# A change to a kernel

A Trainium2 kernel in Tile. Each change is traced through the code before it is run; then its result is given, and at the end why.

## The reference

~~~python
import jax, jax.numpy as jnp
from jax import lax
import numpy as np
D_MODEL = 2048
BATCH = 1
SEQ = 256
DEPTH = 1
GRID_W = 64
GM_GROUPS = 8
GM_HEAD = 128
GM_WIDTH = GM_GROUPS * GM_HEAD
CHUNK = 128
NA_HEADS = 16
NA_HEAD_DIM = 64
NA_WIDTH = NA_HEADS * NA_HEAD_DIM
NA_KR = 8
NA_KC = 16
N_BRANCH = 2
IN_COLS = 2 * GM_WIDTH + 3 * NA_WIDTH + N_BRANCH * D_MODEL
D_FF = 5504
CONV_W = 3
RMS_EPS = 1e-6
LN_EPS = 1e-5
NEG_INF = -1e30
kernel_name = "hybrid_gmlp_natten_convffn_encoder"
def rms_norm(x, g):
    xf = x.astype(jnp.float32)
    y = xf * lax.rsqrt(jnp.mean(xf * xf, axis=-1, keepdims=True) + RMS_EPS)
    return (y * g.astype(jnp.float32)).astype(x.dtype)
def gmlp_branch(uv, ln_g, ln_b, w_s, b_s):
    b, t, _ = uv.shape
    uv = jax.nn.gelu(uv)
    u, v = jnp.split(uv, 2, axis=-1)
    vf = v.astype(jnp.float32)
    mu = jnp.mean(vf, axis=-1, keepdims=True)
    var = jnp.mean(jnp.square(vf - mu), axis=-1, keepdims=True)
    v = ((vf - mu) * lax.rsqrt(var + LN_EPS) * ln_g.astype(jnp.float32)
         + ln_b.astype(jnp.float32)).astype(u.dtype)
    v = v.reshape(b, t // CHUNK, CHUNK, GM_GROUPS, GM_HEAD)
    mixed = jnp.einsum('gpq,bnqgc->bnpgc', w_s, v) + b_s.T[None, None, :, :, None]
    return u * mixed.reshape(b, t, GM_WIDTH)
def neighbourhood_attn(q, k, v, rpb):
    b, t, _ = q.shape
    rows = t // GRID_W
    kr = min(NA_KR, rows)
    def to_grid(z):
        return z.reshape(b, rows, GRID_W, NA_HEADS, NA_HEAD_DIM).transpose(0, 3, 1, 2, 4)
    qg, kg, vg = to_grid(q), to_grid(k), to_grid(v)
    r = jnp.arange(rows)
    row_start = jnp.clip(r - kr // 2, 0, rows - kr)
    row_idx = row_start[:, None] + jnp.arange(kr)[None, :]
    k_blk = kg[:, :, row_idx]
    v_blk = vg[:, :, row_idx]
    c = jnp.arange(GRID_W)
    col_start = jnp.clip(c - NA_KC // 2, 0, GRID_W - NA_KC)
    in_win = (c[None, :] >= col_start[:, None]) & (c[None, :] < col_start[:, None] + NA_KC)
    dr_i = (row_idx - r[:, None]) + (NA_KR - 1)
    dc_i = jnp.clip(c[None, :] - c[:, None], -(NA_KC - 1), NA_KC - 1) + (NA_KC - 1)
    bias = rpb.astype(jnp.float32)[:, dr_i[:, None, :, None], dc_i[None, :, None, :]]
    bias = jnp.where(in_win[None, None, :, None, :], bias, NEG_INF)
    scale = NA_HEAD_DIM ** -0.5
    s = jnp.einsum('bhrcd,bhrikd->bhrcik', qg.astype(jnp.float32),
                   k_blk.astype(jnp.float32)) * scale + bias[None]
    p = jax.nn.softmax(s.reshape(b, NA_HEADS, rows, GRID_W, kr * GRID_W), axis=-1)
    p = p.reshape(b, NA_HEADS, rows, GRID_W, kr, GRID_W)
    o = jnp.einsum('bhrcik,bhrikd->bhrcd', p, v_blk.astype(jnp.float32))
    return o.transpose(0, 2, 3, 1, 4).reshape(b, t, NA_WIDTH).astype(q.dtype)
def mixer_block(x, g_norm, w_in, ln_g, ln_b, w_s, b_s, rpb, w_branch, w_out):
    h = rms_norm(x, g_norm)
    proj = h @ w_in
    uv, qkv, gates = jnp.split(proj, [2 * GM_WIDTH, 2 * GM_WIDTH + 3 * NA_WIDTH], axis=-1)
    q, k, v = jnp.split(qkv, 3, axis=-1)
    y_a = gmlp_branch(uv, ln_g, ln_b, w_s, b_s)
    y_b = neighbourhood_attn(q, k, v, rpb)
    g_a, g_b = jnp.split(jax.nn.sigmoid(gates), 2, axis=-1)
    merged = g_a * (y_a @ w_branch[:GM_WIDTH]) + g_b * (y_b @ w_branch[GM_WIDTH:])
    return x + merged @ w_out
def conv_ffn(x, g_norm, w_up, conv_k, conv_b, w_down):
    h = rms_norm(x, g_norm)
    up = h @ w_up
    t = up.shape[1]
    pad = jnp.pad(up, ((0, 0), (1, 1), (0, 0)))
    up = (pad[:, :t] * conv_k[0] + pad[:, 1:t + 1] * conv_k[1]
          + pad[:, 2:t + 2] * conv_k[2] + conv_b)
    gate, val = jnp.split(up, 2, axis=-1)
    return x + (jax.nn.silu(gate) * val) @ w_down
def setup_inputs(seed: int = 0) -> dict:
    key = jax.random.key(seed)
    ks = jax.random.split(key, 17)
    f32 = jnp.float32
    n = lambda k, s: jax.random.normal(k, s, f32)
    return {
        "x": n(ks[0], (BATCH, SEQ, D_MODEL)),
        "norm_mix": 1.0 + 0.1 * n(ks[1], (DEPTH, D_MODEL)),
        "w_in": n(ks[2], (DEPTH, D_MODEL, IN_COLS)) * D_MODEL ** -0.5,
        "gm_ln_g": 1.0 + 0.1 * n(ks[3], (DEPTH, GM_WIDTH)),
        "gm_ln_b": 0.01 * n(ks[4], (DEPTH, GM_WIDTH)),
        "gm_w_s": n(ks[5], (DEPTH, GM_GROUPS, CHUNK, CHUNK)) * CHUNK ** -0.5,
        "gm_b_s": 1.0 + 0.1 * n(ks[6], (DEPTH, GM_GROUPS, CHUNK)),
        "na_rpb": 0.5 * n(ks[7], (DEPTH, NA_HEADS, 2 * NA_KR - 1, 2 * NA_KC - 1)),
        "w_branch": n(ks[8], (DEPTH, GM_WIDTH + NA_WIDTH, D_MODEL)) * GM_WIDTH ** -0.5,
        "w_out": n(ks[9], (DEPTH, D_MODEL, D_MODEL)) * D_MODEL ** -0.5,
        "norm_ffn": 1.0 + 0.1 * n(ks[10], (DEPTH, D_MODEL)),
        "w_up": n(ks[11], (DEPTH, D_MODEL, 2 * D_FF)) * D_MODEL ** -0.5,
        "conv_k": n(ks[12], (DEPTH, CONV_W, 2 * D_FF)) * CONV_W ** -0.5,
        "conv_b": 0.01 * n(ks[13], (DEPTH, 2 * D_FF)),
        "w_down": n(ks[14], (DEPTH, D_FF, D_MODEL)) * D_FF ** -0.5,
        "norm_final": 1.0 + 0.1 * n(ks[15], (D_MODEL,)),
    }
def reference(x, norm_mix, w_in, gm_ln_g, gm_ln_b, gm_w_s, gm_b_s, na_rpb, w_branch, w_out,
              norm_ffn, w_up, conv_k, conv_b, w_down, norm_final):
    for l in range(DEPTH):
        x = mixer_block(x, norm_mix[l], w_in[l], gm_ln_g[l], gm_ln_b[l], gm_w_s[l], gm_b_s[l],
                        na_rpb[l], w_branch[l], w_out[l])
        x = conv_ffn(x, norm_ffn[l], w_up[l], conv_k[l], conv_b[l], w_down[l])
    return rms_norm(x, norm_final)
_drawn_inputs = setup_inputs
def setup_inputs(seed=0):
    import zlib
    import numpy as np
    out = dict(_drawn_inputs(seed))
    spreads = {}
    factors = {'gm_ln_b': 8.0, 'conv_b': 8.0}
    for name, (base, spread) in spreads.items():
        noise = np.random.default_rng([zlib.crc32(name.encode()), seed]).standard_normal(out[name].shape)
        drawn = base * np.exp(spread * noise) if base else spread * noise
        out[name] = __import__('jax').numpy.asarray(drawn.astype(out[name].dtype))
    for name, factor in factors.items():
        out[name] = (out[name] * factor).astype(out[name].dtype)
    return out
~~~

## The kernel

This version passes the check below. Parts that the changes do not touch are left out, as marked.

~~~python
from contextlib import ExitStack
import concourse.bass as bass
import concourse.tile as tile
from concourse import mybir
from concourse._compat import with_exitstack
from concourse.masks import make_identity
F32 = mybir.dt.float32
BF16 = mybir.dt.bfloat16
F32R = mybir.dt.float32r
AF = mybir.ActivationFunctionType
OP = mybir.AluOpType
AX = mybir.AxisListType
PSUM = bass.MemoryType.PSUM
T = 256
D = 2048
NT = T // 128
KD = D // 128
# ... lines 18 to 20 left out
NAW = 1024
# ... lines 22 to 24 left out
U0, V0, Q0, K0, VA0, GA0, GB0 = 0, 1024, 2048, 3072, 4096, 5120, 7168
RPB_R, RPB_C = 15, 31
NEG = -1e30
ROWS = T // 64
NBLK = 4
# ... lines 30 to 32 left out
HPG = 4
# ... lines 34 to 36 left out
LOAD_AHEAD = 5
SPLIT_AHEAD = 3
WAKE = 9
V_QUADS, V_ORDER = ((5,), (0, 1, 6, 7, 8, 9, 10, 11, 12, 13, 2, 3, 4, 5, 14, 15))
VA_QUADS, VA_ORDER = ((2, 4, 6), (6, 7, 0, 1, 2, 3, 10, 11, 4, 5, 14, 15, 12, 13, 8, 9))
X_TURN = ((0, 0), (3, 1), (4, 2), (5, 3), (1, 4), (2, 5), (6, 6), (7, 9))
SPLIT_TO = (2, 4, 4, 7, 8, 8, 11, 12, 12)
STATS_AT, NORM_AT, LN_AT, LATE_AT, ATTN_AT = ((7, 8, 10, 11, 13, 14, 15, 16), 17, 31, 33, 2)
# ... lines 45 to 60 stand in the diff
PAD = 16
DOWN_PAIRS = (3, 5, 6, 7, 9, 10, 11, 13, 14, 15, 17, 18, 19)
DOWN_QUADS = (DOWN_PAIRS, (2, 4, 5, 6, 8, 9, 10, 12, 13, 14, 16, 17, 18))
DOWN_SPLIT = (6, 10, 14, 18)
DOWN_JOBS = ((1, 3), (5, 7), (9, 11), (13, 17))
FIN_AT = 36
@with_exitstack
def trunk_kernel(ctx, tc, x, x_t, vecs, w_in, ln_g, ln_b, w_st, b_s, rpb, w_branch, w_out, w_up, w_down,
# ... lines 69 to 71 left out
    def pool(name, side="left", bufs=1, space=None):
        kw = {} if space is None else {"space": space}
        st = ExitStack()
        p = st.enter_context(tc.tile_pool(name=name, bufs=bufs, side=side, reuse_waits="tile", **kw))
        return p, st
# ... lines 77 to 84 left out
    hpool = keep("hT")
    turns, turns_st = pool("turns")
    turns = {"p": turns}
    ypool, y_st = pool("yT", "right")
# ... lines 89 to 92 left out
    def plan(src, row0, nk, blocks):
        first = len(pieces)
        for k in range(0, nk, 2):
            pieces.append((src, row0 + k * 128, min(2, nk - k), blocks, 128 * src.shape[-1]))
        return first
    def plan_wide(src, row0, order, c0):
        first = len(pieces)
        for k in order:
            pieces.append((src, row0 + k * 128, 2, (c0, 512, 1, 0), 512))
        return first
    raw, split_t = {}, {}
# ... lines 104 to 106 left out
    def load_to(n):
        while n_loaded[0] < min(n, len(pieces)):
# ... lines 109 to 113 left out
            src, r0, kn, (c0, cn, nb, cs), step = pieces[i]
# ... lines 115 to 117 left out
            ld = src.shape[-1]
            if i == 0:
                for k in range(kn):
                    nc.sync.dma_start(w[:, k, :cn], src[r0:r0 + 128, c0 + k * step:c0 + k * step + cn])
            elif nb == 1:
                nc.sync.dma_start(
                    w[:, :kn, :cn],
                    bass.AP(tensor=src.tensor, offset=src.offset + r0 * ld + c0,
                            ap=[[ld, 128], [step, kn], [1, cn]]))
            else:
                for b in range(nb):
                    nc.sync.dma_start(
                        w[:, :kn, b * cn:(b + 1) * cn],
                        bass.AP(tensor=src.tensor, offset=src.offset + r0 * ld + c0 + b * cs,
                                ap=[[ld, 128], [step, kn], [1, cn]]))
            raw[i] = w
            if i in whole:
                whole[i] = w
    def split_to(n):
        while n_split[0] < min(n, len(pieces)):
            i = n_split[0]
            n_split[0] += 1
            src, r0, kn, (c0, cn, nb, cs), step = pieces[i]
# ... lines 141 to 161 left out
    def at(i, f):
        tasks.setdefault(i, []).append(f)
# ... lines 164 to 176 left out
    def natural(src, row0, nk, c0, cn, acts, done):
        n0 = plan(src, row0, nk, (c0, cn, 1, 0))
        return ("nat", n0, nk, cn, acts, done)
    def stationary(src, row0, nk, c0, cn, nb, cs, acts, done):
        n0 = plan(src, row0, nk, (c0, cn, nb, cs))
        return ("ws", n0, nk, cn * nb, acts, done)
    def spread_products(g, ps, i, h, l):
        kind, n0, nk, m, acts, done = g
        k0 = 2 * (i - n0)
        def high(k):
            for b, p in enumerate(ps):
                nc.tensor.matmul(p, h[:, k - k0, b * 128:(b + 1) * 128], acts(k), start=k == 0, stop=k == nk - 1)
        def low(k):
            for b, p in enumerate(ps):
                nc.tensor.matmul(p[:, :T], l[:, k - k0, b * 128:(b + 1) * 128], acts(k)[:, 0, :],
                                 start=False, stop=False)
        last = k0 + 2 >= nk
        for k in range(k0, min(k0 + 2, nk)):
            if k < nk - 1:
                high(k)
            lows.append(lambda k=k: low(k))
        if len(lows) == 4 or last:
            while lows:
                lows.pop(0)()
        if last:
            high(nk - 1)
# ... lines 203 to 216 left out
    def run_group(g, by_block=0):
# ... lines 218 to 221 left out
        for i in range(n0, n1 - by_block):
            begin(i)
            h, l = split_t.pop(i)
            if ps is None:
                ps = [bank() for _ in range(nblk)]
# ... lines 227 to 240 left out
    def wide(src, row0, order, c0, acts, quads, room, done, sums=None, stored=None, split=None, late=False):
        n0 = plan_wide(src, row0, order, c0)
        boxes = {}
        for q in quads:
            i = n0 + 2 * q
            k = order[2 * q]
            units[i], units[i + 1] = 1, 2
            b = boxes[q] = {}
            ready = split[0].get(k // 2) if split else None
            if stored:
                b["acts"] = {}
                at(i - (ready[0] if ready else 4), lambda b=b, k=k: stored(k // 2, b["acts"]))
            else:
# ... lines 254 to 260 stand in the diff
            halves = late and q == quads[0]
            at(i - 3, lambda i=i, b=b, halves=halves: weight_sums(i, b, room, halves))
            if halves:
                at(i - 2, lambda b=b: b.pop("rest")())
            at(i - 2, lambda b=b: weight_sums_split(b, room))
        return ("wide", n0, order, acts, quads, boxes, done)
    def sum_acts_at(i, j, box, pair, room, name, early=False):
        at(i, lambda: act_sums(pair(), box, room, early))
        at(j, lambda: act_sums_split(box, room, name))
# ... lines 270 to 274 left out
    def act_blocks(w, a11, a21, a12, a22):
        s3, n1, p2, s4 = (w[:, n * 128:(n + 1) * 128] for n in range(4))
        nc.vector.tensor_sub(s3, a11, a21)
        nc.vector.tensor_sub(n1, a22, a21)
        nc.vector.tensor_add(p2, n1, a11)
        nc.vector.tensor_sub(s4, a12, p2)
    def act_sums(a, box, room, early):
        w = room("f", F32)
        f = w[:, 0].rearrange("p (k t) -> p k t", k=2)
        if early:
            for kk in range(2):
                nc.scalar.activation(f[:, kk], xr[:, 2 * a + kk], AF.Copy, scale=gmix[:, 2 * a + kk:2 * a + kk + 1])
        else:
            nc.vector.tensor_add(f, a[:, :, 0, :].bitcast(F32), a[:, :, 1, :].bitcast(F32))
        act_blocks(w[:, 1], *(f[:, k, t * 128:(t + 1) * 128] for k in range(2) for t in range(2)))
        box["w"] = w
    def turned_sums(q, box):
        f, w = mg["f", q], out_sums_room("f", F32)
        act_blocks(w[:, 1], *(f[:, n * 128:(n + 1) * 128] for n in range(4)))
        box["w"] = w
    def act_sums_split(box, room, name):
        w = box.pop("w")
        o = room(name, F32R)
        nc.scalar.activation(o[:, 0], w[:, 1], AF.Copy)
        nc.vector.tensor_sub(o[:, 1], w[:, 1], o[:, 0].bitcast(F32))
        box["s"], box["tile"] = sums_of(o), o
    def sums_of(o):
        return [(o[:, 0, n * 128:(n + 1) * 128], o[:, 1, n * 128:(n + 1) * 128]) for n in range(4)]
    def weight_sums(i, box, room, halves=False):
        r0, r1 = whole.pop(i), whole.pop(i + 1)
        t13, t24 = room("t13", F32), room("t24", F32)
        box["w"] = (t13, t24)
        def rest():
            nc.vector.tensor_add(t24[:, 1], t13[:, 0], r1[:, 1])
            nc.vector.tensor_add(t24[:, 0], r1[:, 0], t24[:, 1])
        nc.vector.tensor_add(t13[:, 0], r0[:, 0], r0[:, 1])
        nc.vector.tensor_add(t13[:, 1], r0[:, 1], r1[:, 1])
        if halves:
            box["rest"] = rest
        else:
            rest()
    def weight_sums_split(box, room):
        u = []
        for name, t in zip(("13", "24"), box.pop("w")):
            h, l = room("h" + name, F32R), room("l" + name, F32R)
            nc.scalar.activation(h, t, AF.Copy)
            nc.vector.tensor_sub(l, t, h.bitcast(F32))
            u.append((h, l))
        split_sums(box, u)
    def split_sums(box, u):
        box["t"] = {1: [x[:, 0] for x in u[0]], 3: [x[:, 1] for x in u[0]],
                    2: [x[:, 1] for x in u[1]], 4: [x[:, 0] for x in u[1]]}
    def run_wide(g, tail=0):
# ... lines 328 to 331 left out
        def first(t, c):
            new = (t, c) not in begun
            begun.add((t, c))
# ... lines 335 to 394 left out
    def load_x(c0, n):
        nc.sync.dma_start(xs[:, :, c0:c0 + n],
                          bass.AP(tensor=x.tensor, offset=x.offset + c0, ap=[[D, 128], [128 * D, NT], [1, n]]))
    def load_xt(k, n, queue=None):
        c = slice(KD + k * T if k else 0, KD + (k + n) * T)
        (queue or nc.sync).dma_start(xall[:, c], x_t[:, c])
# ... lines 401 to 416 left out
    def keep_awake(n):
        for _ in range(n):
            nc.tensor.matmul(wake, idle[:, :128], idle[:, :512], start=True, stop=True)
    keep_awake(WAKE)
    def root(name, ssum, n, eps):
        a, r, s = (const.tile([128, ssum.shape[-1]], F32, name=f"{name}_{c}") for c in "ars")
        nc.vector.tensor_scalar(a, ssum, 1.0 / n, float(eps), op0=OP.mult, op1=OP.add)
# ... lines 424 to 427 left out
    def inverse(a, r, s):
# ... lines 429 to 431 left out
        nc.vector.tensor_scalar(s, s, -0.5, 1.5, op0=OP.mult, op1=OP.add)
        nc.vector.tensor_mul(r, r, s)
        return r
    def bcast_cols(r):
# ... lines 436 to 440 left out
        nc.scalar.activation(rb, p[:, :T], AF.Copy)
        return rb
    def split_pair(p, dsts, gs):
        for kk in range(2):
            nc.scalar.activation(dsts[kk][:, 0, :], p[:, kk * T:(kk + 1) * T], AF.Copy,
                                 scale=1.0 if gs is None else gs[:, kk:kk + 1])
        for kk in range(2):
# ... lines 448 to 450 left out
            else:
                nc.vector.scalar_tensor_tensor(lo, v, gs[:, kk:kk + 1], hi, op0=OP.mult, op1=OP.subtract)
    def split_plain(p, dst):
        nc.scalar.activation(dst[:, 0, :], p, AF.Copy)
        nc.vector.tensor_sub(dst[:, 1, :], p, dst[:, 0, :].bitcast(F32))
    def new_pair(p, name):
        t = p.tile([128, 2, 2, T], F32R, name=name)
        pair_of[p, name] = t
        return [t[:, kk] for kk in range(2)]
    xT, pair_of = [], {}
    for c in range(KD // 2):
        xT += new_pair(hpool, f"h{c}")
    x_pairs = [pair_of[hpool, f"h{c}"] for c in range(KD // 2)]
    def x_split(k):
        a, g = xT[k], gmix[:, k:k + 1]
        if k:
            nc.scalar.activation(a[:, 0, :], xr[:, k], AF.Copy, scale=g)
        else:
            nc.vector.tensor_scalar(a[:, 0, :], xr[:, k], g, None, op0=OP.mult)
        nc.vector.scalar_tensor_tensor(a[:, 1, :], xr[:, k], g, a[:, 0, :].bitcast(F32), op0=OP.mult, op1=OP.subtract)
    def x_chunk(c):
        for k in (2 * c, 2 * c + 1):
            x_split(k)
    yT = []
    first_rooms = ("t13", "t24", "h13", "h24", "l13", "l24", "s0", "s1", "s2")
# ... lines 476 to 484 stand in the diff
    def post_sums(P, x, spare):
        p1, p5, p6, p7 = P
        (x11, x12), (x21, x22) = x
        nc.scalar.activation(x11, p1, AF.Copy)
        nc.vector.tensor_sub(spare, x11, p6)
        nc.vector.tensor_add(x12, p5, spare)
        nc.vector.tensor_add(x21, p7, spare)
        nc.vector.tensor_add(x22, p5, x21)
# ... lines 493 to 502 left out
    def ev_v(ps, i):
        add_sums(ps, gm_pool["v4"])
        su = gm_pool["sum"] = const.tile([128, NT], F32, name="vsum")
        def gelu(t):
            v = gm_pool["v"][t]
            nc.scalar.activation(v, v, AF.Gelu_apprx_tanh, scale=st1["r"][:, t:t + 1], accum_out=su[:, t:t + 1])
# ... lines 509 to 511 left out
    def ln_stats():
        i = cur[0]
        nm = const.tile([128, NT], F32, name="nmu")
        s2 = const.tile([128, NT], F32, name="vs2")
# ... lines 516 to 518 left out
        nc.vector.tensor_scalar(nm, su, -1.0 / GMW, None, op0=OP.mult)
        box = {}
# ... lines 521 to 524 left out
        def scale():
            nc.vector.tensor_add(s2, s4[:, :, 0], s4[:, :, 1])
            box["r"] = rstd("ln", s2, GMW, LN_EPS)
            nc.vector.tensor_mul(nr, nm, box["r"])
        def normal(t):
            v = gm_pool["v"][t]
            nc.scalar.activation(v, v, AF.Identity, scale=box["r"][:, t:t + 1], bias=nr[:, t:t + 1])
# ... lines 532 to 537 left out
        at(i + 2, scale)
# ... lines 539 to 556 left out
    def combine(ps):
        outs = []
        bs = []
        for p in ps:
            t = turns["p"].tile([128, T], F32, name="tb", bufs=3)
            nc.scalar.activation(t, p[:, T:], AF.Copy)
# ... lines 563 to 580 left out
    at_pool = {}
# ... lines 582 to 587 left out
    def ev_va(ps, i):
        add_sums(ps, at_pool["va4"])
        va = at_pool["va"]
        def scale():
            for t in range(NT):
                nc.scalar.activation(va[t], va[t], AF.Copy, scale=st1["r"][:, t:t + 1])
        def windows(r):
            for b in range(NBLK):
                c0 = (r % 2) * 64 + WIN0[b]
# ... lines 597 to 606 left out
    def ev_qk(j):
        def done(ps, i):
            a = combine(ps)
            rows_of = (slice(0, 64), slice(64, 128))
            def spread(b):
                A = at_pool["p"]
# ... lines 613 to 617 left out
                for s in range(2):
                    own, oth = rows_of[s], rows_of[1 - s]
                    qs = A.tile([128, T], F32R, name=f"qs{s}")
# ... lines 621 to 633 left out
    def bias_start(i, g):
        A = at_pool["p"]
        runs = []
        def load(b, r):
# ... lines 638 to 640 left out
            nc.gpsimd.dma_start(
                runs[t][half * 64 + r:half * 64 + 64:ROWS, :, :RUN],
                bass.AP(tensor=rpb.tensor,
                        offset=rpb.offset + (g * HPG * RPB_R + ROWS + r) * RPB_C + WIN0[b] - 16 * b,
                        ap=[[1, 16], [RPB_R * RPB_C, HPG], [1, RUN]]))
        def keep_window(b):
            t, half = divmod(b, 2)
            own = slice(half * 64, (half + 1) * 64)
            bias = at_pool["bias", g][own, t]
            low = {0: 7, NBLK - 1: 23}.get(b, 15)
            high = {0: 22, NBLK - 1: 38}.get(b, 30)
            sides = [(1, -4 * low, 0, 16 if b == NBLK - 1 else WIN), (-1, 4 * high + 3, 16 if b == 0 else 0, WIN)]
            if b == NBLK - 1:
                sides = sides[::-1]
            def select(dst, src, n, side):
                sign, base, k0, k1 = side
                nc.gpsimd.affine_select(out=dst[:, :, k0:k1], in_=src[:, :, k0:k1] if src is dst else src,
                                        pattern=[[0, n], [4 * sign, k1 - k0]], compare_op=OP.is_ge, fill=NEG,
                                        base=base + 4 * sign * k0, channel_multiplier=sign)
            for h in range(HPG):
                run = runs[t][own, h]
                select(bias[:, h].rearrange("p (i k) -> p i k", k=WIN),
                       bass.AP(tensor=run.tensor, offset=run.offset, ap=[run.ap[0], [RPB_C, ROWS], [1, WIN]]),
# ... lines 664 to 666 left out
        def mask(t):
            if t == 0:
                at_pool["bias", g] = A.tile([128, NT, HPG, 128], F32, name="bias")
# ... lines 670 to 675 left out
    def attend(hp, i):
        A = at_pool["p"]
        box = {}
        def scores():
            Q, K, KL = at_pool.pop(("qk", hp))
            pp = [bank() for _ in range(2)]
            for s in range(2):
                for t in range(NT):
                    o = pp[s][:, t * ROWS * UNION:(t + 1) * ROWS * UNION].rearrange("p (r c) -> p r c", r=ROWS)
                    c, k0 = slice(t * 128, (t + 1) * 128), WIN0[2 * t]
                    for n, k in enumerate((K[s], KL[s])):
                        nc.tensor.matmul(o, Q[s][:, c], k.rearrange("p (r c) -> p r c", r=ROWS)[:, :, k0:k0 + UNION],
                                         start=n == 0, stop=n == 1)
            sc = A.tile([128, 2, NT, 128], F32, name="sc", bufs=2)
            bias = at_pool["bias", 2 * hp // HPG]
            for s in range(2):
                for half in range(2):
                    own = slice(half * 64, (half + 1) * 64)
                    v = pp[s][own, :NT * ROWS * UNION].rearrange("p (t r c) -> p t r c", t=NT, c=UNION)
                    nc.vector.scalar_tensor_tensor(
                        sc[own, s].rearrange("p t (r c) -> p t r c", c=WIN), v[:, :, :, half * 8:half * 8 + WIN], 0.125,
                        bias[own, :, (2 * hp + s) % HPG].rearrange("p t (r c) -> p t r c", c=WIN),
                        op0=OP.mult, op1=OP.add)
            mx = const.tile([128, 2, NT], F32, name="mx", bufs=2)
            sm = const.tile([128, 2, NT], F32, name="sm", bufs=2)
            nc.vector.tensor_reduce(mx, sc, axis=AX.X, op=OP.max, negate=True)
            box.update(p=sc, mx=mx, sm=sm)
            if hp % 2 and hp < HEADS // 2 - 1:
                bias_start(cur[0] + 1, hp // 2 + 1)
        def soft():
            sc, mx, sm = box["p"], box["mx"], box["sm"]
            for s in range(2):
                for t in range(NT):
                    nc.scalar.activation(sc[:, s, t, :], sc[:, s, t, :], AF.Exp, bias=mx[:, s, t:t + 1],
                                         accum_out=sm[:, s, t:t + 1])
            nc.vector.reciprocal(sm, sm)
        def weigh():
# ... lines 713 to 719 stand in the diff
            pp = bank()
            for s in range(2):
                for t in range(NT):
                    c = (s * NT + t) * 128
                    nc.tensor.transpose(pp[:, c:c + 128], sc[:, s, t, :], ident)
            nc.scalar.activation(pT.rearrange("p a b c -> p (a b c)"), pp, AF.Copy)
            box["pT"] = pT
        def apply():
            pT = box["pT"]
            pp = bank()
            for b in range(NBLK):
                for s in range(2):
                    h, q = 2 * hp + s, (b % 2) * 64
                    nc.tensor.matmul(pp[s * 64:(s + 1) * 64, b * 64:(b + 1) * 64],
                                     at_pool["v"][:, b, h * 64:(h + 1) * 64], pT[:, s, b // 2, q:q + 64],
                                     start=True, stop=True, skip_group_check=True)
            at_pool["done"] = at_pool.get("done", 0) + 1
            y = yT[GMG + hp]
            nc.scalar.activation(in_blocks(y[:, 0, :]), packed(pp[:, :T]), AF.Copy)
# ... lines 739 to 745 stand in the diff
    def gate_tile(br):
        mg["t", br] = mg["p"].tile([128, NT, 1024], F32, name=f"g{br}")
    def ev_gate(br, j):
        def done(ps, i):
            if j == 0:
                gate_tile(br)
            g = mg[br, j] = mg["t", br][:, :, j * 512:(j + 1) * 512]
            for t in range(NT):
                nc.scalar.activation(g[:, t, :], ps[t], AF.Sigmoid, scale=st1["r"][:, t:t + 1])
        return done
    def ev_gate_sums(br):
        def done(P, i):
            def go():
                gate_tile(br)
                mg["x", br] = [[mg["t", br][:, t, c * 512:(c + 1) * 512] for c in range(2)] for t in range(NT)]
                post_sums(P, mg["x", br], junk)
            at(i + 1, go)
        return done
    def ev_gate_wide(br):
        def done(ps, i):
            g = mg["t", br]
            add_sums(ps, mg["x", br])
            def sigmoid():
                for t in range(NT):
                    nc.scalar.activation(g[:, t, :], g[:, t, :], AF.Sigmoid, scale=st1["r"][:, t:t + 1])
            at(i + 1, sigmoid)
            for c in range(2):
                mg[br, 2 + c] = g[:, :, c * 512:(c + 1) * 512]
        return done
    def ev_branch(br, j):
        def done(ps, i):
            g = mg[br, j]
            for t in range(NT):
                nc.vector.tensor_mul(g[:, t, :], ps[t], g[:, t, :])
            if br == 1:
                for t in range(NT):
                    nc.vector.tensor_add(g[:, t, :], g[:, t, :], mg[0, j][:, t, :])
                at(i + 1 if j == 3 else g_gw[1][1] + 2 if j == 1 else i + 2, lambda: turn_m(j))
        return done
    def open_m(half):
        p, mg["m_st", half] = pool(f"mT{half}")
        for c in range(half * 4, half * 4 + 4):
            mg["mT"] += new_pair(p, f"m{c}")
            mg["pairs"].append(pair_of[p, f"m{c}"])
    mg["mT"], mg["pairs"] = [], []
    def turn_m(j):
        g = mg[1, j]
        for k2 in range(2):
# ... lines 794 to 800 left out
            if k // 2 in OUT_PAIRS:
                f = mg["f", k // 2] = mg["fp"].tile([128, 512], F32, name=f"f{k // 2}")
                nc.scalar.activation(f, p, AF.Copy)
            split_pair(p, mg["mT"][k:k + 2], None)
    rs = {}
    def ev_sums(j, room):
        def done(P, i):
# ... lines 808 to 811 left out
            def first_half():
                ab, cd = room("t13", F32), room("t24", F32)
                m["v"], m["u3"], m["w"] = cd[:, 0], cd[:, 1], ab[:, 0]
                nc.scalar.activation(ab[:, 0], p1, AF.Copy)
# ... lines 816 to 865 left out
    ff = {}
    def ev_up(f0, nb):
        def done(ps, i):
# ... lines 869 to 890 left out
            def gate(b, g, v):
# ... lines 892 to 898 left out
            def sums():
                own["w"] = ff["more"].tile([128, 512], F32, name="sw")
                act_blocks(own["w"], *(own[k][:, t * 128:(t + 1) * 128] for k in range(2) for t in range(2)))
            def sums_split():
                o = ff["more"].tile([128, 2, 512], F32R, name="so")
# ... lines 904 to 934 left out
    def finish_start():
        fin["part"] = const.tile([128, NT], F32, name="part")
        nc.vector.tensor_reduce(fin["part"], fin["ss"][:, :, 0:2], axis=AX.X, op=OP.add)
        nc.vector.tensor_scalar(fin["part"], fin["part"], 1.0 / D, RMS_EPS, op0=OP.mult, op1=OP.add)
    def finish(ps, t, c):
# ... lines 940 to 942 left out
        if c == 0:
            fin["y", t] = hpool.tile([128, 2, 512], F32, name=f"h{t}")
        y = fin["y", t]
        nc.vector.tensor_mul(y[:, c], x2[:, t, 1024 + c * 512:1536 + c * 512], fin["g", 2 + c])
        if c == 0:
# ... lines 948 to 950 left out
            nc.vector.tensor_scalar(pt, fin["ss"][:, t, 2:3], 1.0 / D, fin["part"][:, t:t + 1], op0=OP.mult, op1=OP.add)
# ... lines 952 to 954 left out
        nc.scalar.activation(q, ss, AF.Sqrt, scale=1.0 / D, bias=pt)
        nc.vector.tensor_scalar(a, ss, 1.0 / D, pt, op0=OP.mult, op1=OP.add)
        nc.vector.reciprocal(r, q)
        nc.vector.scalar_tensor_tensor(e, r, r, a, op0=OP.mult, op1=OP.mult)
        nc.vector.tensor_scalar(e, e, -0.5, 1.5, op0=OP.mult, op1=OP.add)
        nc.vector.tensor_mul(both, r, e)
        def write():
            v = x2[:, t]
            o = out[0, t * 128:(t + 1) * 128]
            for u, w in ((v[:, :768], v[:, :768]), (y[:, 1], v[:, 1536:])):
                nc.vector.tensor_scalar(w, u, r, e, op0=OP.mult, op1=OP.mult)
            for u, w in ((y[:, 0], v[:, 1024:1536]), (v[:, 768:1024], v[:, 768:1024])):
                nc.scalar.activation(w, u, AF.Copy, scale=both)
# ... lines 968 to 974 left out
    w_in2 = w_in[0]
    w_br, w_o, w_u, w_d = w_branch[0], w_out[0], w_up[0], w_down[0]
    xt = lambda k: xT[k]
    s_room = {}
    def sums_room(name, dt):
        return s_room["p"].tile([128, 2, 512], dt, name=name)
    xsq = const.tile([128, NT, 4], F32)
    def x_root():
        s = const.tile([128, NT], F32, name="ss1")
        nc.vector.tensor_reduce(s, xsq, axis=AX.X, op=OP.add)
# ... lines 985 to 988 left out
    first_sums = {2 * q: {} for q, _, _ in X_SUMS}
    g_v = wide(w_in2, 0, V_ORDER, V0, xt, V_QUADS, first_room, (ev_v_sums, ev_v), first_sums)
    g_va = wide(w_in2, 0, VA_ORDER, VA0, xt, VA_QUADS, first_room, (ev_va_sums, ev_va), first_sums)
    for n, (q, i, j) in enumerate(X_SUMS):
        sum_acts_at(i, j, first_sums[2 * q], lambda q=q: q,
                    lambda name, dt, i=i: first_room("s2" if name == "f" and i < 16 else name, dt), f"s{n}", True)
    g_u = [stationary(w_in2, 0, KD, U0 + j * 512, 512, 1, 0, xt, ev_u(j)) for j in range(2)]
    def g_qk(j):
        return stationary(w_in2, 0, KD, Q0 + j * 256, 256, 2, K0 - Q0, xt, ev_qk(j))
    def g_gate(br, j):
        return natural(w_in2, 0, KD, (GA0, GB0)[br] + j * 512, 512, xt, ev_gate(br, j))
    def g_branch(br, j):
        return natural(w_br, br * 1024, 8, j * 512, 512, lambda k: yT[br * 8 + k], ev_branch(br, j))
# ... lines 1002 to 1016 stand in the diff
            u.append([tile_of(pair, p + n) for p in "hl"])
            for t, src in zip(u[-1], kept[pair, g][n]):
                nc.gpsimd.dma_start(t.bitcast(F32), src)
# ... lines 1020 to 1031 stand in the diff
            nc.vector.tensor_add(w[:, d], w[:, a], w[:, b])
        def split(c):
            w = box["w"][:, c:c + 2]
            h = box[c] = room().tile([128, 2, 512], F32R, name=high(c))
            nc.scalar.activation(h, w, AF.Copy)
            nc.vector.tensor_sub(w.bitcast(F32R), w, h.bitcast(F32))
        def write(c, n):
            for dst, v in zip(kept[pair, g][n], (box[c].bitcast(F32), box["w"][:, c:c + 2])):
# ... lines 1040 to 1046 stand in the diff
    def split_rows(name, pair, g):
        return {m: [dram.tile([128, 2, 512], F32, name=f"{name}_{h}{m}_{pair}_{g}") for h in "hl"]
                for m in ("13", "24")}
    def out_split_tile(pair, name):
        if pair == OUT_SET:
            return hpool.tile([128, 2, 512], F32R, name=out_room[name])
        return rs["twice"].tile([128, 2, 512], F32R, name=name)
    t_kept = {}
    g_o = [wide(w_o, 0, OUT_ORDER[g], g * 1024, lambda k: mg["mT"][k], OUT_QUADS[g], sums_room,
                (ev_sums(2 * g, sums_room), ev_out(g)), m_sums, split=(OUT_SPLIT[g], split_read(t_kept, g, out_split_tile)), late=g == 0) for g in range(2)]
    dram = keep("dram", space=bass.MemoryType.DRAM)
# ... lines 1058 to 1076 stand in the diff
        at(i + 1, lambda n=n, q=q: act_sums_split(m_sums[2 * q], out_sums_room, f"s{n}"))
    g_up = []
    for f in range(0, NF, 2):
        nb = min(2, NF - f)
        g_up.append(stationary(w_u, 0, KD, f * 128, nb * 128, 2, DFF, lambda k: rs["h", k], ev_up(f, nb)))
    h_room = {n: f"h{i}" for i, n in enumerate(("t13", "t24", "h13", "h24", "l13", "l24", "s0", "s1"))}
    def down_room(name, dt):
        return hpool.tile([128, 2, 512], dt, name=h_room[name])
    def stored(pair, box):
        n = ff["turn"] = (ff.get("turn", -1) + 1) % 3
        o = ff["twice"].tile([128, 2, 512], F32R, name="s2") if n == 2 else down_room(f"s{n}", F32R)
        nc.gpsimd.dma_start(o.bitcast(F32), ff["kept"][pair])
        box["s"] = sums_of(o)
    def down_split_tile(pair, name):
        return ff["twice"].tile([128, 2, 512], F32R, name=name)
    d_kept = {}
    def down_order(g):
        free = [p for p in range(NF // 2) if p not in DOWN_PAIRS]
        kept = list(DOWN_PAIRS)
        pairs = [(kept if q in DOWN_QUADS[g] else free).pop(0) for q in range(NF // 2)]
        return tuple(2 * p + kk for p in pairs for kk in range(2)) + (NF - 1,)
    g_dn = [wide(w_d, 0, down_order(g), g * 1024, lambda k: ff["a"][k], DOWN_QUADS[g], down_room,
                 (ev_sums(2 * g, down_room), ev_down if g == 0 else finish), stored=stored,
                 split=({p: (6, 6) for p in DOWN_SPLIT}, split_read(d_kept, g, down_split_tile))) for g in range(2)]
    ff["kept"] = {p: dram.tile([128, 2, 512], F32, name=f"sums{p}") for p in DOWN_PAIRS}
    for p, turn in zip(DOWN_SPLIT, DOWN_JOBS):
# ... lines 1103 to 1109 stand in the diff
    for n, (c, _) in enumerate(X_TURN[2:]):
        preload.setdefault(n + 4, []).append(lambda c=c: load_xt(2 * c, 2))
    for n, i in enumerate(LOAD_ROWS):
        preload.setdefault(i, []).append(lambda n=n: load_x(512 * n, 512))
    at(0, lambda: x_split(0))
    at(0, lambda: split_to(1))
    at(1, lambda: x_split(2 * first_chunk))
    at(1, lambda: split_to(3))
    at(1, lambda: x_split(2 * first_chunk + 1))
    for c, i in X_TURN[2:]:
        at(i, lambda c=c: x_chunk(c))
    def x_stats(c, t):
        nc.scalar.activation(junk, xs[:, t, c * 512:(c + 1) * 512], AF.Square, accum_out=xsq[:, t, c:c + 1])
    for n, i in enumerate(STATS_AT):
        at(i, lambda n=n: x_stats(*divmod(n, 2)))
# ... lines 1125 to 1133 left out
    for n, (dst, src) in enumerate(((gm_pool["g"], ln_g), (gm_pool["b"], ln_b),
                                    (gm_pool["bs"].rearrange("p a b -> p (a b)"), b_s))):
        preload[LOAD_LN[n]] = [lambda dst=dst, src=src: nc.sync.dma_start(
            dst, bass.AP(tensor=src.tensor, offset=src.offset, ap=[[0, 128], [1, GMW]]))]
    preload.setdefault(LOAD_LATE, []).append(load_late)
    def open_attn():
        xin_st.close()
        A, at_pool["st"] = pool("attn")
        at_pool["p"] = A
        at_pool["kl"] = [A.tile([128, T], F32R, name=f"kl{s}") for s in range(2)]
        for s in range(2):
            nc.gpsimd.memset(at_pool["kl"][s][(1 - s) * 64:(2 - s) * 64].bitcast(F32), 0.0)
        at_pool["v"] = A.tile([128, NBLK, NAW], F32, name="vw")
        bias_start(g_u[1][1] + 2, 0)
        at_pool["jobs"], at_pool["jobs_st"] = pool("jobs")
    at(g_u[0][1] + ATTN_AT, open_attn)
    run_wide(g_v)
    run_wide(g_va)
    for g in g_u:
# ... lines 1153 to 1166 stand in the diff
        run_group(g)
    for g in g_gw:
        run_wide(g)
    s_st.close()
    open_m(1)
    s_room["p"], s_room["st"] = pool("sums")
    for g in g_m2:
        run_group(g)
    rs["ss"] = const.tile([128, NT, 4], F32, name="ss_2")
    def open_x2():
        f_st.close()
        mg_st.close()
        y_st.close()
        xp, xp_st = pool("x2", "right")
        ctx.push(xp_st)
        rs["x2"] = xp.tile([128, NT, D], F32, name="x2")
        rs["twice"], rs["twice_st"] = pool("twice")
        for j in range(4):
            at(g_o[0][1] + (2 if j < 2 else 9), lambda j=j: load_residual(j))
    at(g_o[0][1] + 2, open_x2)
    for g in g_o:
        run_wide(g)
    rs["twice_st"].close()
# ... lines 1190 to 1196 stand in the diff
    ff["a"] = [ff["ap"][k // 2][:, k % 2] for k in range(NF)]
    turns["p"], turns_st = pool("turns2")
    ff["more"], more_st = pool("more")
    fc = {}
    def open_conv():
        ff["p"], fc["st"] = pool("conv", "right")
    at(g_up[0][1] + 3, open_conv)
    for g in g_up:
        run_group(g)
    def open_twice():
        more_st.close()
        turns_st.close()
        ff["twice"], twice_st = pool("twice")
        ctx.push(twice_st)
    at(g_dn[0][1] + 3, open_twice)
    def open_fin():
        fc["st"].close()
        fin["p"], fin_st = pool("fin", "right")
        ctx.push(fin_st)
        for _ in range(2):
# ... lines 1217 to 1219 left out
    def load_fin():
        j = fin["next"] = fin.get("next", -1) + 1
        fin["g", j] = fin["p"].tile([128, 512], F32, name="gfin", bufs=2)
        nc.gpsimd.dma_start(fin["g", j], bass.AP(tensor=norm_final.tensor, offset=norm_final.offset + j * 512,
# ... lines 1224 to 1233 left out
def kernel(**inputs):
# ... lines 1235 to 1252 left out
    for i, (shape, dtype) in enumerate(_OUTS):
# ... lines 1254 to 1260 left out
~~~

## The check

Each version is built for the chip and then run in the instruction-level simulator with its race detector on. The run must end, and the outputs must be finite and agree with the reference within bounds. A version can fail by a data race, a semaphore race, a deadlock, NaN or inf, wrong values, a read of memory that it has not written, or a refusal by the build. The simulator fills memory that was never written with NaN and refuses most reads of bytes that still belong to an earlier tile. Tile gives a tile its slot at its first write; tiles of one tag take their slots in the order in which the code first writes them, while other ready work may be reordered; a deadlock over slots is found when the kernel is built.

## Change 1, to the kernel above

~~~diff
--- before.py
+++ after.py
@@ -45,16 +45,21 @@
 LOAD_ROWS, LOAD_WS, LOAD_LN, LOAD_LATE = ((8, 11, 14, 17), 30, (24, 26, 28), 20)
 GELU_AT = (21, 18)
 X_SUMS = ((1, 5, 6), (2, 12, 13), (6, 18, 19))
-GATE_KEPT, GATE_MADE = (1, 2, 6), 4
-GATE_QUADS = ((0, 2, 4, 6), (2, 4, 6))
-GATE_ORDER = ((2, 3, 0, 1, 4, 5, 6, 7, 12, 13, 10, 11, 8, 9, 14, 15), (0, 1, 6, 7, 2, 3, 10, 11, 4, 5, 14, 15, 12, 13, 8, 9))
+GATE_KEPT, GATE_MADE = (1, 2, 6), (0, 3, 4)
+GATE_QUADS = ((0, 1, 2, 4, 5, 6), (1, 2, 4, 5, 6))
+GATE_ORDER = ((2, 3, 0, 1, 4, 5, 10, 11, 12, 13, 6, 7, 8, 9, 14, 15), (10, 11, 0, 1, 2, 3, 14, 15, 4, 5, 6, 7, 12, 13, 8, 9))
+GATE_SPLIT = ({0: (4, 6, 5), 3: (4, 6, 6)}, {0: (4, 6, 6), 3: (4, 6, 6)})
+GATE_FIRST = (40, (44, 46, 48, 48), (49, 51))
+GATE_JOB = (3, (6, 6, 7, 7), (9, 12))
+GATE_SUMS = ((0, 38, 40, "y4", "y5"), (3, 39, 40, "y6", "y7"))
+GATE_LATE, Y_LATE = 4, 44
 KEEP_AT = (22, 25, 29)
 OUT_PAIRS = (0, 1, 2, 3, 4)
 OUT_SUMS = (1, 3, 6, 9, 13)
 OUT_QUADS = ((1, 2, 3, 4, 5),) * 2
 OUT_ORDER = ((10, 11, 0, 1, 6, 7, 2, 3, 8, 9, 4, 5, 12, 13, 14, 15),) * 2
 OUT_SET = 3
-OUT_JOB = (10, (12, 12, 13, 14), (17, 20))
+OUT_JOB = (10, (15, 15, 15, 15), (17, 20))
 OUT_SPLIT = ({3: (16, 14), 4: (5, 5)}, {3: (12, 10), 4: (12, 10)})
 TURN_X2 = (13, 1)
 Y_GAP = 224
@@ -254,7 +259,7 @@
                 b["acts"] = sums[k]
             if ready:
                 halved.add(i)
-                for n, lead in zip(("13", "24"), ready):
+                for n, lead in zip(("13", "24"), ready[-2:]):
                     at(i - lead, lambda b=b, k=k, n=n: split[1](k // 2, b, n))
                 continue
             whole[i] = whole[i + 1] = None
@@ -476,9 +481,15 @@
     def first_room(name, dt):
         return ypool.tile([128, 2, 512], dt, name=f"y{first_rooms.index('t13' if name == 'f' else name)}")
     def open_y():
+        late = [n for *_, w, o in GATE_SUMS for n in (w, o)]
         for k in range(KD // 2):
-            yT.extend(new_pair(ypool, f"y{k}"))
+            yT.extend([None, None] if f"y{k}" in late else new_pair(ypool, f"y{k}"))
         ypool.tile([128, Y_GAP // 4], F32, name="gap")
+        def rest():
+            for n in late:
+                k = 2 * int(n[1:])
+                yT[k:k + 2] = new_pair(ypool, n)
+        at(Y_LATE, rest)
     groups = []
     st1 = {}
     gm_pool = {}
@@ -713,7 +724,7 @@
             sc, sm = box["p"], box["sm"]
             for s in range(2):
                 for t in range(NT):
-                    nc.vector.tensor_scalar(sc[:, s, t, :], sc[:, s, t, :], sm[:, s, t:t + 1], None, op0=OP.mult)
+                    nc.scalar.activation(sc[:, s, t, :], sc[:, s, t, :], AF.Copy, scale=sm[:, s, t:t + 1])
         def turn():
             sc = box["p"]
             pT = A.tile([128, 2, NT, 128], F32, name="pT", bufs=1)
@@ -739,7 +750,7 @@
             nc.vector.tensor_sub(in_blocks(y[:, 1, :]), packed(pp[:, :T]), in_blocks(y[:, 0, :]).bitcast(F32))
         at(i, scores)
         at(i + 1, soft)
-        at(i + 2, weigh)
+        at(i + 3, weigh)
         at(i + 5, turn)
         at(i + 8, apply)
     mg = {}
@@ -1002,15 +1013,9 @@
     g_at = [g_qk(0), g_gate(0, 0), g_qk(1), g_gate(1, 0), g_qk(2), g_gate(0, 1), g_qk(3), g_gate(1, 1),
             g_branch(0, 0), g_branch(0, 1)]
     g_m = [g_branch(1, 0), g_branch(1, 1)]
-    x_sums, m_sums = ({2 * q: {} for q in qs} for qs in (GATE_KEPT + (GATE_MADE,), OUT_PAIRS))
-    g_gw = [wide(w_in2, 0, GATE_ORDER[br], (GA0, GB0)[br] + 1024, xt, GATE_QUADS[br], sums_room,
-                 (ev_gate_sums(br), ev_gate_wide(br)), x_sums) for br in range(2)]
-    g_m2 = [g_branch(br, j) for j in (2, 3) for br in range(2)]
-    out_room = {n: f"h{m}" for m, n in enumerate(("s0", "s1", "s2", "s3", "h13", "l13", "h24", "l24"))}
-    def out_sums_room(name, dt):
-        if name in ("s0", "s1", "s2", "s3"):
-            return hpool.tile([128, 2, 512], dt, name=out_room[name])
-        return sums_room("l24" if name == "f" else name, dt)
+    m_sums = {2 * q: {} for q in OUT_PAIRS}
+    g_kept, x_kept = {}, {}
+    gate_turn = [0]
     def split_read(kept, g, tile_of):
         def read(pair, box, n):
             u = box.setdefault("u", [])
@@ -1020,12 +1025,27 @@
             if len(u) == 2:
                 split_sums(box, u)
         return read
-    def split_ahead(src, kept, room, high, queue, pair, g, load_at, adds, splits, later):
+    def kept_sums(pair, box):
+        o = sums_room(f"s{gate_turn[0]}", F32R)
+        gate_turn[0] = (gate_turn[0] + 1) % 3
+        nc.gpsimd.dma_start(o.bitcast(F32), x_kept[pair])
+        box["s"] = sums_of(o)
+    g_gw = [wide(w_in2, 0, GATE_ORDER[br], (GA0, GB0)[br] + 1024, xt, GATE_QUADS[br], sums_room,
+                 (ev_gate_sums(br), ev_gate_wide(br)), stored=kept_sums,
+                 split=(GATE_SPLIT[br], split_read(g_kept, br, lambda pair, name: sums_room("k" + name, F32R))))
+            for br in range(2)]
+    g_m2 = [g_branch(br, j) for j in (2, 3) for br in range(2)]
+    out_room = {n: f"h{m}" for m, n in enumerate(("s0", "s1", "s2", "s3", "h13", "l13", "h24", "l24"))}
+    def out_sums_room(name, dt):
+        if name in ("s0", "s1", "s2", "s3"):
+            return hpool.tile([128, 2, 512], dt, name=out_room[name])
+        return sums_room("l24" if name == "f" else name, dt)
+    def split_ahead(src, kept, room, high, queue, pair, g, c0, load_at, adds, splits, later, raw=None, last=False):
         box = {}
         def load():
-            w = box["w"] = room().tile([128, 4, 512], F32, name="tw")
+            w = box["w"] = (at_pool[raw] if raw else room()).tile([128, 4, 512], F32, name="tw")
             ld = src.shape[-1]
-            queue.dma_start(w, bass.AP(tensor=src.tensor, offset=src.offset + pair * 256 * ld + g * 1024,
+            queue.dma_start(w, bass.AP(tensor=src.tensor, offset=src.offset + pair * 256 * ld + c0,
                                            ap=[[ld, 128], [128 * ld, 2], [1, 1024]]))
         def add(d, a, b):
             w = box["w"]
@@ -1040,7 +1060,10 @@
                 queue.dma_start(dst, v)
         at(load_at, load)
         for i, (d, a, b) in zip(adds, ((0, 0, 1), (1, 1, 3), (3, 0, 3), (2, 2, 3))):
-            at(i, lambda d=d, a=a, b=b: add(d, a, b))
+            if last:
+                at(i - 1, lambda i=i, d=d, a=a, b=b: at(i, lambda: add(d, a, b)))
+            else:
+                at(i, lambda d=d, a=a, b=b: add(d, a, b))
         for i, c, name in zip(splits, (0, 2), ("13", "24")):
             at(i, lambda c=c: split(c))
             at(i + later, lambda c=c, name=name: write(c, name))
@@ -1058,19 +1081,43 @@
     for n, (pair, g) in enumerate((pair, g) for g in range(2) for pair in OUT_SPLIT[g]):
         t_kept[pair, g] = split_rows("out", pair, g)
         i = g_at[2 * n][1]
-        split_ahead(w_o, t_kept, lambda: at_pool["jobs"], lambda c: f"th{c}", nc.sync, pair, g, i + OUT_JOB[0], [i + a for a in OUT_JOB[1]],
-                    [i + a for a in OUT_JOB[2]], 4)
-    x_kept = {q: dram.tile([128, 2, 512], F32, name=f"xsums{q}") for q in GATE_KEPT}
+        split_ahead(w_o, t_kept, lambda: at_pool["jobs"], lambda c: f"th{c}", nc.sync, pair, g, g * 1024, i + OUT_JOB[0], [i + a for a in OUT_JOB[1]],
+                    [i + a for a in OUT_JOB[2]], 4, last=True)
+    for n, (pair, br) in enumerate((pair, br) for br in range(2) for pair in GATE_SPLIT[br]):
+        g_kept[pair, br] = split_rows("gate", pair, br)
+        i, (a, b, c) = (g_at[2 * n][1], GATE_JOB) if n else (0, GATE_FIRST)
+        split_ahead(w_in2, g_kept, lambda: at_pool["jobs"],
+                    lambda c: f"th{c}", nc.sync, pair, br, (GA0, GB0)[br] + 1024, i + a, [i + k for k in b],
+                    [i + k for k in c], 3, "jobs2" if n else "jobs")
     def keep_sums(q):
         nc.gpsimd.dma_start(x_kept[q], first_sums[2 * q]["tile"].bitcast(F32))
-    def kept_sums(n, q):
-        o = sums_room(f"s{n}", F32R)
-        nc.gpsimd.dma_start(o.bitcast(F32), x_kept[q])
-        x_sums[2 * q]["s"] = sums_of(o)
     for n, q in enumerate(GATE_KEPT):
         at(KEEP_AT[n], lambda q=q: keep_sums(q))
-        at(g_gw[0][1] - 4 + n, lambda n=n, q=q: kept_sums(n, q))
-    sum_acts_at(g_gw[0][1] - 1, g_gw[0][1] + 1, x_sums[2 * GATE_MADE], lambda: x_pairs[GATE_MADE], sums_room, "s3")
+    for q in GATE_KEPT + GATE_MADE:
+        x_kept[q] = dram.tile([128, 2, 512], F32, name=f"xsums{q}")
+    def sums_job(q, i, j, tiles):
+        box = {}
+        def sums():
+            w, box["o"] = tiles()
+            box["w"], a = w, x_pairs[q]
+            f = w[:, 0].rearrange("p (k t) -> p k t", k=2)
+            nc.vector.tensor_add(f, a[:, :, 0, :].bitcast(F32), a[:, :, 1, :].bitcast(F32))
+            act_blocks(w[:, 1], *(f[:, k, t * 128:(t + 1) * 128] for k in range(2) for t in range(2)))
+        def split():
+            w, o = box["w"], box["o"]
+            nc.scalar.activation(o[:, 0], w[:, 1], AF.Copy)
+            nc.vector.tensor_sub(o[:, 1], w[:, 1], o[:, 0].bitcast(F32))
+        at(i, sums)
+        at(j, split)
+        at(j + 2, lambda: nc.gpsimd.dma_start(x_kept[q], box["o"].bitcast(F32)))
+    def in_y(names):
+        return [ypool.tile([128, 2, 512], dt, name=n) for n, dt in zip(names, (F32, F32R))]
+    def in_jobs():
+        t = at_pool["jobs2"].tile([128, 4, 512], F32, name="tw")
+        return t[:, :2], t[:, 2:].bitcast(F32R)
+    for q, i, j, w, o in GATE_SUMS:
+        sums_job(q, i, j, lambda w=w, o=o: in_y((w, o)))
+    sums_job(GATE_MADE[-1], g_at[8][1] + GATE_LATE, g_at[8][1] + GATE_LATE + 1, in_jobs)
     for n, q in enumerate(OUT_PAIRS):
         i = g_m2[0][1] + OUT_SUMS[n]
         at(i, lambda n=n, q=q: turned_sums(q, m_sums[2 * q]))
@@ -1103,7 +1150,7 @@
         for g in range(2):
             d_kept[p, g] = split_rows("down", p, g)
             i = g_up[turn[g]][1]
-            split_ahead(w_d, d_kept, lambda: ff["more"], lambda c: "so", nc.gpsimd, p, g, i, range(i + 6, i + 10), (i + 10, i + 12), 0)
+            split_ahead(w_d, d_kept, lambda: ff["more"], lambda c: "so", nc.gpsimd, p, g, g * 1024, i, range(i + 6, i + 10), (i + 10, i + 12), 0)
     first_chunk = X_TURN[1][0]
     preload[2] = [lambda: load_xt(2 * first_chunk, 1)]
     preload[3] = [lambda: load_xt(2 * first_chunk + 1, 1)]
@@ -1153,14 +1200,17 @@
         run_group(g)
     run_group(g_at[0])
     G_st.close()
+    at_pool["jobs2"], jobs2_st = pool("jobs2")
     mg["p"], mg_st = pool("merge", "right")
     mg["fp"], f_st = pool("turned", "right")
     for g in g_at[1:]:
         run_group(g)
     run_group(g_m[0])
     assert at_pool["done"] == HEADS // 2
+    jobs2_st.close()
     at_pool["jobs_st"].close()
     at_pool["st"].close()
+    turns_st.close()
     open_m(0)
     s_room["p"], s_st = pool("sums")
     for g in g_m[1:]:
@@ -1190,7 +1240,6 @@
     s_room["st"].close()
     for half in (1, 0):
         mg["m_st", half].close()
-    turns_st.close()
     fa, fa_st = pool("act")
     ctx.push(fa_st)
     ff["ap"] = [fa.tile([128, min(2, NF - k), 2, T], F32R, name=f"a{k // 2}") for k in range(0, NF, 2)]
~~~

### Trace

1. The hunks in order:
 - Constants: gate quads, orders, splits and jobs; `OUT_JOB` adds move to +15.
 - `wide`: leads become `ready[-2:]`.
 - `open_y`: y4 to y7 are made late, at piece 44.
 - `weigh`: moves to ACT and to i+3.
 - `x_sums` becomes the DRAM-backed `kept_sums`, with rooms s0 to s2 and k-prefixed split tiles.
 - `split_ahead`: gains `c0`, `raw`, `last`.
 - New gate jobs and `sums_job` (tiles in ypool, or in jobs2).
 - The down call passes `g * 1024`.
 - Pools: jobs2 opens, and `turns_st` closes earlier.

2. Piece numbers. `plan_wide` appends 16 pieces, so g_v is 0–15 and g_va 16–31. The g_u groups start at 32 and 40. g_at[0] is 48, and each 16-row group takes 8 pieces, so g_at[2]=64, [4]=80, [6]=96, [8]=112. Branches take 4 pieces: g_m[0]=120, g_m[1]=124, g_gw[0]=128, g_gw[1]=144. The change adds no pieces.

3. Do the orders match the stored sums? `GATE_ORDER[0]` at 2q for q=0,1,2,4,5,6 gives k=2,0,4,12,6,8, pairs 1,0,2,6,3,4. For br 1, q=1,2,4,5,6 gives 0,2,4,6,12, pairs 0,1,2,3,6. Both orders hold each k once. Kept (1,2,6) plus made (0,3,4) covers every pair, and pairs 0 and 3 are quads in both branches, so the split reads are used.

4. Leads. For (4,6,5), `ready[0]`=4 times `stored`, and `ready[-2:]`=(6,5) times "13" and "24". OUT and DOWN tuples have two entries, so the slice leaves them alone. DOWN's `ready[0]` is still 6. Is the sums pool open by then? The earliest uses are 128−4=124 and 130−6=124. `s_room["p"]` is set after `run_group(g_m[0])`, whose last piece is 123. Piece 124 begins in g_m[1], after the assignment. Closed with no piece to spare.

5. Sums rooms. Branch 0 reads land at 124,126,128,132,134,136 into s0,s1,s2,s0,s1,s2. Quad 128 has both pieces by 129, before s0 is refilled at 132; s2 of quad 132 is refilled at 136. Branch 1 goes at 142,144,148,150,152 into s0,s1,s2,s0,s1. There s0 of quad 146 is refilled at 150, and s1 of 148 at 152. The split tiles kh13 and the rest serve quads 130, 138, 146, 154, with refills at 132, 140, 148: each starts after the previous quad's second piece. `run_wide` is not printed, but Tile's release waits cover a late matmul.

6. Who writes `x_kept`? Pairs 1,2,6 come from `keep_sums` at 22,25,29. The dict is filled while the program is set up, before any run, so the deferred lambdas find the tiles. Pairs 0 and 3 are made at 38 and 39, split at 40, stored at 42. Pair 4 is made at 116, split at 117, stored at 119. The first reads are 126 (pair 0), 134 (pair 3) and 136 (pair 4). All are written earlier.

7. ypool. The job tiles y4 to y7 are [128,2,512] fp32, 4 KiB, the same as a [128,2,2,256] pair. Earlier owners of y4 to y7 are l13, l24, s0, s1, whose readers are in g_v and g_va, ended by piece 31. Does the `None` in yT get read? y4 to y7 are yT[8:16], indexed by `yT[GMG + hp]` in `apply` and by g_branch(1,·). `rest` fills them at 44. `apply` comes at least eight pieces after a g_qk result, hence past 48. The call of `open_y` is not printed; `at(Y_LATE, rest)` should be registered in time. `rest` calls `tile` at 44, after the job's first writes at 38 to 40, so the order for each tag holds.

8. The first gate job: load 40, adds 44,46,48,48, splits 49 and 51, writes 52 and 54. The jobs pool is opened in `open_attn` at 32+2=34. Later gate jobs load at 67, 83, 99 into jobs2's "tw", and jobs2 opens after g_at[0], before 56 begins. Their th0/th2 tiles share jobs with the out jobs: out n=0 splits 65/68, writes 69/72; gate n=1 splits 73/76, writes 76/79; out n=1 splits 81/84, writes 85/88; gate n=2 splits 89/92. Each write precedes the next use. The last gate write is 111 and `in_jobs` takes "tw" at 116. The last out write is 96+20+4=120, inside g_m[0], before the pools close.

9. Could the `last` deferral lose or reorder adds? At i−1, four lambdas each append to tasks[i], in the listed order: w0+=w1, w1+=w3, w3=w0+w3, w2+=w3. Piece i has not begun, so nothing is dropped. Splits at +17 follow adds at +15. The result matches `weight_sums` with w0..w3 = r0[0], r0[1], r1[0], r1[1].

10. Address: `pair*256*ld + c0`, c0 = 6144 or 8192, 1024 columns ending at 9216, the width of w_in (2048+3072+4096). In bounds. Down and out pass `g * 1024`, the old value.

11. `weigh` on ACT: `activation` Copy with a [P,1] `scale`, in place on SBUF fp32. The Trainium skill allows a per-partition pointer scale. `reciprocal` at i+1 writes `sm`; Tile orders ACT after it. `turn` at i+5 follows i+3.

12. `sums_job` operands: hi+lo of `x_pairs` on VectorE, `act_blocks` into w[:,1], split into an F32R view. In `in_jobs` w and o are disjoint halves of one 16 KiB/2 = 8 KiB tile. The DMA is F32 on both ends, so there is no cast.

13. Pools. The closing order jobs2, jobs, attn, turns reverses the printed openings. After that, is turns["p"] used? `combine` serves q/k, finished in g_at, and then `turns2` replaces it before g_up. Lines 794–800 of `turn_m` are unseen; their printed parts use mT and `fp`.

14. Space: sums trades s3 for four 4 KiB tiles, +12 KiB, offset in part by turns' 3 KiB of tb and whatever else it holds; jobs2 adds 8 KiB where G was just closed. The total cannot be formed from the printed lines.

15. Forecast: every traced write precedes its read, and reuse is ordered. The riskiest new access is the piece-124 use of the sums pool, closed by `s_room["p"], s_st = pool("sums")` standing before `for g in g_m[1:]`. What remains is unseen space and the `open_y` call time. A pass is expected.

Verdict before the run: it passes the check (chance of passing: 83 in 100).

### Result

The version passed the check. It also gave the right result on a Trainium2 chip.

## Why change 1 passed

A near version gave wrong values:

~~~text
output 0 (1, 256, 2048): relative error 1.263e-01 (under 2e-2 is asked for); farthest at (0, 232, 569): 2.868914842605591 for 2.0790507793426514
~~~

From that version to this one (the hunks that bear on the fault; 10 others are left out):

~~~diff
--- before.py
+++ after.py
@@ -259,5 +260,5 @@
             if ready:
                 halved.add(i)
-                for n, lead in zip(("13", "24"), ready):
+                for n, lead in zip(("13", "24"), ready[-2:]):
                     at(i - lead, lambda b=b, k=k, n=n: split[1](k // 2, b, n))
                 continue
~~~

The easiest thing to break was the order in which the two halves of a stored gate split are read. `split_read` appends each read to one list with `u.append(...)`, whichever name it was given, and `split_sums(box, u)` takes `u[0]` as "13" and `u[1]` as "24". So "13" must be read first. That rule comes from the code.

`GATE_SPLIT` entries hold three leads, the first being that of `stored`. With `ready[-2:]`, (4, 6, 5) reads "13" at i-6 and "24" at i-5, and (4, 6, 6) reads both at i-6 in zip order, "13" first.

The near version zipped ("13", "24") with the whole tuple, so with the leads printed above "13" got lead 4 and "24" lead 6. For each of the four gate splits "24" was appended first. The bytes under each name were right, but products 1 and 3 took the "24" blocks and 2 and 4 the "13" blocks. Everything stays finite and ordered, which fits the message: relative error 1.263e-01 and no race. The message does not name the pair; the code shows the swap on every schedule. The near version's ten other hunks are not printed, so they cannot be traced here.

The trace in hindsight. The forecast was right. One step is false, in a count: step 14 has sums trade s3 alone for four tiles, +12 KiB, but the removed `sum_acts_at(..., sums_room, "s3")` also took the 4 KiB tile "f" in `act_sums`, so the growth is 8 KiB; the forecast did not turn on it. Step 4 came nearest to the fault of the near version: it gives "`ready[-2:]`=(6,5) times "13" and "24"", but asks only whether the sums pool is open by piece 124, not whether `u` must fill with "13" first, which is what the near run turned on. Steps 5, 6 and 8, recounted, hold. Steps 5, 7, 13 and 14 leaned on left-out lines (`run_wide`, the call of `open_y`, `turn_m`, the space total); the pass settles the fit of the space and the call time for this version.

To carry over. When a tuple of leads gains an entry, recount which entry each name is zipped with, and check whether the consumer collects results by call order rather than by name.
